# A change to a kernel

A Trainium2 kernel in raw Bass. Each change is traced through the code before it is run; then its result is given, and at the end why.

## The inputs

From the reference program:

~~~python
D_MODEL = 1024
BATCH = 1
SEQ = 256
DEPTH = 2
GRID_W = 64
CTX_LEN = 256
N_MIXERS = 2
NORM_EPS = 1e-6
DN_QK_HEADS = 8
DN_V_HEADS = 16
DN_HEAD_K = 128
DN_HEAD_V = 128
DN_KEY_DIM = DN_QK_HEADS * DN_HEAD_K
DN_VAL_DIM = DN_V_HEADS * DN_HEAD_V
DN_CONV_DIM = 2 * DN_KEY_DIM + DN_VAL_DIM
DN_CONV_K = 5
DN_CHUNK = 64
DN_IN_DIM = DN_CONV_DIM + DN_VAL_DIM + 4 * DN_V_HEADS
DT_MIN = 0.001
DT_MAX = 0.1
ATT_Q_HEADS = 8
ATT_KV_HEADS = 2
ATT_HEAD_DIM = 128
ATT_Q_DIM = ATT_Q_HEADS * ATT_HEAD_DIM
ATT_KV_DIM = ATT_KV_HEADS * ATT_HEAD_DIM
ATT_IN_DIM = ATT_Q_DIM + 2 * ATT_KV_DIM + ATT_Q_DIM
ATT_BLOCK = 128
ROPE_THETA = 10000.0
N_DN_LAYERS = (DEPTH + N_MIXERS - 1) // N_MIXERS
N_ATT_LAYERS = DEPTH // N_MIXERS
F32 = jnp.float32
DEPTH_2 = 1
SSM_INNER = D_MODEL
SSM_HEAD_DIM = 64
SSM_HEADS = SSM_INNER // SSM_HEAD_DIM
SSM_GROUPS = 2
SSM_STATE = 128
SSM_CONV = 5
SSM_CHUNK = 128
SSM_CONV_DIM = SSM_INNER + 2 * SSM_GROUPS * SSM_STATE
RWKV_DIM = D_MODEL // 2
def setup_inputs(seed=0):
    out = dict(first_inputs(seed))
    for name, value in second_inputs(seed + 1).items():
        if name != "x":
            out[name + "_2"] = value
    return out
def setup_inputs(seed=0):
    import zlib
    import numpy as np
    out = dict(_drawn_inputs(seed))
    spreads = {}
    factors = {'norm_g': 6.199,
     'dn_o_norm_g': 8.0,
     'att_q_norm_g': 8.0,
     'att_k_norm_g': 8.0,
     'ssm_conv_b_2': 3.872,
     'ssm_d_2': 25.423,
     'rwkv_w_up_2': 3.593,
     'rwkv_a0_2': 3.328,
     'rwkv_a_up_2': 5.298,
     'rwkv_k_k_2': 101.581,
     'rwkv_k_a_2': 2.794,
     'rwkv_ln_w_2': 4.522,
     'rwkv_ln_b_2': 22.853,
     'hgrn_norm_w_2': 3.966,
     'ssm_norm_w_2': 4.314,
     'norm2_w_2': 2.899}
    for name, (base, spread) in spreads.items():
        noise = np.random.default_rng([zlib.crc32(name.encode()), seed]).standard_normal(out[name].shape)
        drawn = base * np.exp(spread * noise) if base else spread * noise
        out[name] = __import__('jax').numpy.asarray(drawn.astype(out[name].dtype))
    for name, factor in factors.items():
        out[name] = (out[name] * factor).astype(out[name].dtype)
    return out
~~~

## The kernel

This version passes the check below. Parts that the changes do not touch are left out, as marked.

~~~python
import math
from contextlib import ExitStack, contextmanager
import numpy as np
import concourse.bass as bass
from concourse import mybir
F32 = mybir.dt.float32
ALU = mybir.AluOpType
ACT = mybir.ActivationFunctionType
AX = mybir.AxisListType
P = 128
D = 1024
KT = D // P
CTX = 256
SEQ = 256
TOK = CTX + SEQ
TT = TOK // P
CHUNK = 1024
SLOTS = 6
EPS = 1e-6
# ... lines 20 to 23 left out
ATT_Q = 8
ATT_KV = 2
# ... lines 26 to 32 left out
    half = s // 64 == t // 64
# ... lines 34 to 40 left out
    rot = np.zeros((P, P))
# ... lines 42 to 51 left out
    half = s // 64 == t // 64
# ... lines 53 to 78 left out
FF = 22
# ... lines 80 to 91 left out
class Chain:
    def __init__(self, eng, sem):
        self.eng, self.sem, self.n = eng, sem, {}
    def __call__(self, ins, event=None):
        event = event or self.sem
        ins.then_inc(event, 1)
        self.n[event.num] = self.n.get(event.num, 0) + 1
        self.eng.wait_ge(event, self.n[event.num])
def inverse_root(nc, pool, C, x, ready, done, n=1):
    pool.wait_ge(ready, n)
    nc.gpsimd.tensor_tensor(x, x, C("mhalf")[:, 0:1].to_broadcast(list(x.shape)), ALU.pow).then_inc(done, 1)
    pool.wait_ge(done, n)
def column_sums(nc, C, out, x, n):
    for i in range(n):
        last = nc.tensor.matmul(out[:, i:i + 1], x[:, P * i:P * i + P], C("ones")[:, 0:1], start=True, stop=True)
    return last
def spread(nc, C, out, cols, n):
    for i in range(n):
        last = nc.tensor.transpose(out[:, P * i:P * i + P], cols[:, i:i + 1].to_broadcast([P, P]), C("ident"))
    return last
# ... lines 112 to 115 left out
        self.turn = 0
# ... lines 117 to 120 left out
        self.turn = 1 - self.turn
# ... lines 122 to 136 left out
        self.at, self.set, self.ready, self.cleared = 0, 0, 0, 0
# ... lines 138 to 162 left out
    def turn(self, n):
        self.nc.sync.sem_clear(self.some(self.set, 0, n))
        self.set = 1 - self.set
        self.cleared = sets.taken
# ... lines 167 to 222 left out
        for at in range(self.part, self.part + count):
# ... lines 224 to 244 left out
    pairs = (count - 3) // 2
# ... lines 246 to 251 left out
def accumulate(nc, out, lhs, rhs):
    n = len(lhs)
    for k in range(n):
        last = nc.tensor.matmul(out, lhs[k], rhs[k], start=(k == 0), stop=(k == n - 1))
    return last
# ... lines 257 to 299 left out
            link(nc.vector.tensor_tensor(pick[:, :], C("ident")[:, 0:2], C("ident")[:, 32:34], ALU.add))
            link(nc.vector.tensor_tensor(pick[:, :], pick[:, :], C("ident")[:, 64:66], ALU.add))
            link(nc.vector.tensor_tensor(pick[:, :], pick[:, :], C("ident")[:, 96:98], ALU.add), s["picked"])
# ... lines 303 to 311 left out
        def _(pool):
            inverse_root(nc, pool, C, rs[:, 0:tiles], s["mean"], s["root"])
# ... lines 314 to 324 left out
        def _(pe):
            pe.wait_ge(s["added"], KT - 1)
            column_sums(nc, C, bank[0], sq[:, 0, :], tiles).then_inc(s["summed"], 1)
            pe.wait_ge(s["root"], 1)
            spread(nc, C, bank[1], rs, tiles).then_inc(s["spread"], 1)
# ... lines 330 to 340 left out
            link(nc.vector.tensor_scalar(rs[:, 0:tiles], bank[0][:, 0:tiles], 1.0 / D, EPS, ALU.mult, ALU.add), s["mean"])
# ... lines 342 to 347 left out
def linear(nc, st, bank, count, per_body, src, n_tok, evacuate, k_tiles=KT):
# ... lines 349 to 383 left out
G, NGC, BETA, NEG_EG, EG, BEND, GL = range(7)
# ... lines 385 to 458 left out
def delta_heads(nc, st, bank, banks, C, CS, u, sc, conv_cols, o_cols, gated, spare):
    order = ((0, 1, 2, 3), (1, 0, 3, 2))
    LAST, SCAN, REST = 1, ((0, 4, 4), (4, 4, 3), (4, 4, 3), (4, 4, 0)), 2
    with ExitStack() as es:
        sb = lambda name, shape: es.enter_context(nc.sbuf_tensor(name, shape, F32))
# ... lines 464 to 469 left out
        kn = sb("kn", [P, TOK])
        v_t = sb("v_t", [P, TT, 2, P])
# ... lines 472 to 477 left out
        zt = sb("zt", [P, 2, TOK])
        qkd = spare[:, 4:8, :]
        inv_t = sb("inv_t", [P, 4, TOK])
        half = lambda n: slice(64 * n, 64 * n + 64)
# ... lines 482 to 487 left out
        sums = lambda n, w: banks[:, n:n + 2, 0:w]
# ... lines 489 to 501 left out
        rc = sb("rc", [P, 2 * TT])
        short = es.enter_context(nc.sbuf_tensor("short", [P, 3 * P], mybir.dt.bfloat16))
        th = y
        sq = gram_kq[:, :, :].rearrange("p a t -> p (a t)")
# ... lines 506 to 509 left out
        def tile(a, t):
            return a[:, P * t:P * t + P]
# ... lines 512 to 514 left out
            def _(pool):
                nc.gpsimd.memset(raw[:, :, :, :], 0.0).then_inc(s["padded"], 1)
                nc.gpsimd.memset(inv_t[:, :, :], 0.0).then_inc(s["padded"], 1)
                pool.wait_ge(s["padded"], 2)
            @block.vector
            def _(dve):
                link = Chain(dve, s["dve_own"])
                for n, name in enumerate(("ident", "neg_f", "neg_b")):
                    link(nc.vector.tensor_copy(short[:, P * n:P * n + P], C(name)))
                for hb in range(2):
                    link(nc.vector.tensor_copy(eye[half(hb), :], C("ident")[half(hb), half(hb)]))
                link(nc.vector.tensor_copy(lower[:, :, :, half(0)], lower[:, :, :, half(1)]))
# ... lines 527 to 550 left out
            def gate(self, act, link, j):
                act.wait_ge(self.s["proj"], 5 + j)
                bank_m = self.places[(4 + j) % len(self.places)]
                link(nc.scalar.activation(self.zs[:, j, :], bank_m[:, :], ACT.Copy))
                link(nc.scalar.activation(zt[:, j, :], bank_m[:, :], ACT.Tanh, scale=0.5))
# ... lines 556 to 572 left out
            def mean(self, dve, link):
                dve.wait_ge(self.s["ssum"], 1)
                link(nc.vector.tensor_scalar(rc[:, :], bank[2][:, 0:2 * TT], 4 * EPS, None, ALU.add), self.s["mean"])
            def root(self, pool):
                inverse_root(nc, pool, C, rc[:, :], self.s["mean"], self.s["root"])
            def spread(self, pe):
                pe.wait_ge(self.s["root"], 1)
                for m in range(2):
                    spread(nc, C, bank[3 + m], rc[:, TT * m:TT * m + TT], TT).then_inc(self.s["spread"], 1)
            def scaled(self, dve, link):
                for m, (out, factor) in enumerate(((kn, 1.0), (qn, P ** -0.5))):
                    dve.wait_ge(self.s["spread"], m + 1)
                    link(nc.vector.scalar_tensor_tensor(out[:, :], y[:, m, :], factor, bank[3 + m][:, :], ALU.mult, ALU.mult),
                         self.s["kq_norm"])
# ... lines 587 to 627 left out
            def _(sp):
                st.ahead(sp, DN_GROUP, 0)
# ... lines 630 to 643 left out
            def _(pool):
                front.root(pool)
# ... lines 646 to 685 left out
        def body(n, offset, more=True):
# ... lines 687 to 692 left out
            with stage(nc, names + front_names) as (s, block):
                front = Front(s, zs_of[len(heads) % 2], hs_of[len(heads) % 2])
                @block.sync
                def _(sp):
                    if more:
                        st.ahead(sp, DN_GROUP, offset)
# ... lines 699 to 719 left out
                            mm = nc.tensor.transpose(tile(bank[2 * (c % 2) + c // 2], t), tile(a_t[:, c, :], t), C("ident"))
                        mm.then_inc(s["a_done"], 1)
                    for t in range(TT):
                        mm = nc.tensor.transpose(tile(bank[6], t), tile(kn, t), C("ident"))
                    mm.then_inc(s["turned"], 1)
                    for t in range(TT):
                        mm = nc.tensor.transpose(tile(bank[7], t), tile(y[:, 2, :], t), C("ident"))
# ... lines 727 to 734 left out
                    def turn(lv, d):
                        if lv:
                            pe.wait_ge(s["t_out"], 2 * (lv - 1) + d + 1)
                        for t in range(TT):
                            mm = nc.tensor.transpose(tile(bank[4 + d], t), inv[:, d, 2 * t:2 * t + 2, :].rearrange("p s e -> p (s e)"),
                                                     C("ident"))
                        mm.then_inc(s["t_turned"], 1)
# ... lines 742 to 762 left out
                                mm = nc.tensor.transpose(tile(bank[6], t), tile(y[:, 3, :], t), C("ident"))
# ... lines 764 to 842 left out
                            mm = nc.tensor.transpose(tile(bank[3 + j], t), od[:, 0, t, P * j:P * j + P], C("ident"))
                        mm.then_inc(s["o_turned"], 1)
                @block.scalar
                def _(act):
                    link = Chain(act, s["act_own"])
                    act.wait_ge(s["turned"], 1)
                    link(nc.scalar.activation(k_t[:, :, :], four(bank[6][:, :]), ACT.Copy), s["turned_out"])
                    def values(j):
                        act.wait_ge(s["turned"], j + 2)
# ... lines 852 to 869 left out
                    for step in range(TT):
                        for d in range(2 if step else 0):
                            r, t = 2 * step + d, order[d][step]
                            act.wait_ge(s["qs_done"], 2 * step)
                            for j in range(2):
                                link(nc.scalar.activation(tile(qs[:, d, :], j), tile(bank[1], 2 * d + j), ACT.Copy,
                                                          scale=col(EG, 2 * j + d, t)), s["qs_out"] if j else None)
# ... lines 877 to 879 left out
                        for d in range(2):
                            r, t = 2 * step + d, order[d][step]
                            for j in range(2):
                                link(nc.scalar.activation(tile(vn[:, d, :], j), tile(bank[2], 2 * d + j), ACT.Copy,
                                                          scale=col(BETA, 2 * j + d, t)),
                                     s["vn_ready"] if j and step == TT - 1 else None)
                                if step < TT - 1:
                                    link(nc.scalar.activation(tile(ve[:, d, :], j), tile(bank[2], 2 * d + j), ACT.Copy,
                                                              scale=col(BEND, 2 * j + d, t)), s["vn_ready"] if j else None)
# ... lines 889 to 898 left out
                    if more:
# ... lines 900 to 907 left out
                        act.wait_ge(s["z_ready"], 1)
# ... lines 909 to 911 left out
                def _(dve):
# ... lines 913 to 951 left out
                            link(nc.vector.scalar_tensor_tensor(zs[:, :, :], zt[:, :, :], 1.0, zs[:, :, :], ALU.add, ALU.mult), s["z_ready"])
# ... lines 953 to 968 left out
                    if more:
                        front.mean(dve, link)
# ... lines 971 to 974 left out
                    link(nc.vector.tensor_reduce(ms[:, :], o_sq.rearrange("p (a e) -> p a e", e=P), AX.X, ALU.add))
                    link(nc.vector.tensor_scalar(ms[:, :], ms[:, :], 1.0 / P, EPS, ALU.mult, ALU.add), s["o_mean"])
                    if more:
                        front.scaled(dve, link)
                        front.conv(dve, link, 3)
                        for c in range(4):
                            front.chain(dve, link, c)
                        front.silu(dve, link, 3)
                    for j in range(2):
                        dve.wait_ge(s["o_turned"], j + 1)
                        out = gated[:, bass.ds(n * 2 + j, 1), :].rearrange("p a t -> p (a t)")
# ... lines 986 to 1122 stand in the diff
ST = SEQ // P
RWKV_DECAY = 0.6065306597
RWKV_LN_EPS = 64e-5
def flat(a):
    return a.rearrange("p a b -> p (a b)")
def sigmoid_of_tanh(nc, out, th):
    return nc.vector.tensor_scalar(out, th, 0.5, 0.5, ALU.mult, ALU.add)
S_AC, S_DT = range(2)
S_PER_HEAD = 2 * 2 * ST
def ssd_steps(nc, bank, C, u, w_dt, dt_rows, a_rows, sc, tmp):
    n = ST * 32
    x, e, lg, gx, dt = (tmp[:, i, 0:n] for i in range(5))
# ... lines 1135 to 1138 left out
    with stage(nc, "raw x_ready e_ready ln_ready g_ready sums a_ready") as (s, block):
        @block.tensor
        def _(pe):
            for t in range(ST):
                for k in range(KT):
                    mm = nc.tensor.matmul(bank[0][:, 32 * t:32 * t + 32], u[:, k, CTX + P * t:CTX + P * t + P], w_dt[:, k, :],
# ... lines 1145 to 1156 left out
            mm.then_inc(s["sums"], 1)
        @block.scalar
        def _(act):
            link = Chain(act, s["act_own"])
            link(nc.scalar.activation(a_rows, a_rows, ACT.Exp), s["a_ready"])
            act.wait_ge(s["x_ready"], 1)
            link(nc.scalar.activation(e, gx, ACT.Exp), s["e_ready"])
            act.wait_ge(s["x_ready"], 2)
            link(nc.scalar.activation(gx, lg, ACT.Ln), s["ln_ready"])
        @block.vector
        def _(dve):
# ... lines 1168 to 1181 left out
            dve.wait_ge(s["sums"], 1)
# ... lines 1183 to 1185 left out
def ssd_conv(nc, st, bank, p, conv_cols, bias_cols, work, src, beside):
# ... lines 1187 to 1189 left out
        def _(pool):
            nc.gpsimd.memset(raw[:, :, :], 0.0).then_inc(s["padded"], 1)
            pool.wait_ge(s["padded"], 1)
    def body(i, offset):
        tile = lambda m: p[:, bass.ds(i * 6 + (8 + m), 1), :].rearrange("p a t -> p (a t)")
        with stage(nc, "kept conv tanh x_summed x_out") as (s, block):
            extra = Beside(nc, st, src, beside, 4, [bank[m][:, 0:SEQ] for m in range(4)], s, i)
            @block.sync
            def _(sp):
                st.ahead(sp, 4, offset)
            @block.tensor
            def _(pe):
                for _ in range(4):
                    extra.sum_tile(pe)
# ... lines 1204 to 1214 left out
            def _(dve):
# ... lines 1216 to 1218 left out
                def silu(m):
                    dve.wait_ge(s["tanh"], m + 1)
# ... lines 1221 to 1233 left out
def ssd_heads(nc, st, bank, C, cs, p, sc, d_cols, ys, work, src, beside):
    cb, x_t, e, m_t, xl, hs, th, z, dl = work
    wide = lambda a: a.rearrange("p (s t) -> p s t", s=2)
    with stage(nc, "cb_done turned out") as (s, block):
        @block.tensor
        def _(pe):
# ... lines 1240 to 1244 left out
            for t in range(ST):
                for k in range(KT):
                    mm = nc.tensor.transpose(bank[2 + 2 * t + k // 4][:, P * (k % 4):P * (k % 4) + P], p[:, 8 + k, P * t:P * t + P],
                                             C("ident"))
                    if k % 4 == 3:
                        mm.then_inc(s["turned"], 1)
        @block.scalar
        def _(act):
            link = Chain(act, s["act_own"])
            for n in range(4):
                act.wait_ge(s["turned"], n + 1)
                link(nc.scalar.activation(x_t[:, n // 2, 512 * (n % 2):512 * (n % 2) + 512], bank[2 + n][:, :], ACT.Copy))
        @block.vector
        def _(dve):
            link = Chain(dve, s["dve_own"])
            for g in range(2):
                dve.wait_ge(s["cb_done"], g + 1)
                for d in range(2):
                    link(nc.vector.tensor_tensor(cb[:, d, g, :], bank[g][:, :], cs(f"ssd_order{4 * d}", 4), ALU.mult))
    def col(hh, q, d, t):
        at = hh * S_PER_HEAD + q * 2 * ST + d * ST + t
        return hs[:, at:at + 1]
    heads = 4
    def body(i, offset):
# ... lines 1269 to 1271 left out
            def _(sp):
                st.ahead(sp, 4, offset)
# ... lines 1274 to 1357 left out
    over = lambda v, w: v.unsqueeze(2).to_broadcast([P, v.shape[1], w])
# ... lines 1359 to 1363 left out
        def _(pool):
            inverse_root(nc, pool, C, rc[:, 0:16], s["mean"], s["root"])
# ... lines 1366 to 1449 left out
            link(nc.vector.tensor_scalar(rc[:, 0:16], bank[0][:, 0:16], 1e-12, None, ALU.add), s["mean"])
# ... lines 1451 to 1465 left out
    half = lambda n: slice(64 * n, 64 * n + 64)
# ... lines 1467 to 1470 left out
    pair = lambda n, lo, hi: banks[:, n:n + 2, lo:hi]
# ... lines 1472 to 1476 left out
        def _(pool):
            nc.gpsimd.memset(m_t[:, :, :, :], 0.0).then_inc(s["clear"], 1)
            pool.wait_ge(s["clear"], 1)
        @block.vector
        def _(dve):
            every = cs("lev_b0", 2 * LEVELS).rearrange("p (d n e) -> p d n e", d=2, e=P)
            for hb in range(2):
                nc.vector.tensor_copy(lev[half(hb), 1], every[half(hb), 0, 0:levels, half(hb)]).then_inc(s["lev_in"], 1)
                nc.vector.tensor_copy(lev[half(hb), 0], every[half(hb), 1, 0:levels, half(hb)]).then_inc(s["lev_in"], 1)
                nc.vector.tensor_copy(eye[half(hb), :], C("ident")[half(hb), half(hb)]).then_inc(s["eye_in"], 1)
            dve.wait_ge(s["lev_in"], 4)
            dve.wait_ge(s["eye_in"], 2)
# ... lines 1489 to 1497 left out
            def _(sp):
                st.ahead(sp, 3, 3 * i)
# ... lines 1500 to 1528 left out
                def turned(out, x):
                    for t in range(ST):
                        mm = nc.tensor.transpose(out[:, P * t:P * t + P], x[:, P * t:P * t + P], C("ident"))
                    return mm
# ... lines 1533 to 1555 left out
                def turn(lv, d):
                    if lv:
                        pe.wait_ge(s["t_out"], 2 * (lv - 1) + d + 1)
                    for t in range(ST):
                        mm = nc.tensor.transpose(bank[4 + d][:, P * t:P * t + P],
                                                 inv[:, d, 2 * t:2 * t + 2, :].rearrange("p h e -> p (h e)"), C("ident"))
                    mm.then_inc(s["t_turned"], 1)
# ... lines 1563 to 1623 left out
                        nc.tensor.matmul(out, C("ident"), states[:, d, k - 1, :], start=True, stop=False)
# ... lines 1625 to 1751 left out
                    link(nc.vector.tensor_tensor(split(q_t[:, d, :]), have, split(kr[:, d, 1, :]), ALU.add), s["q_ready"])
# ... lines 1753 to 1770 left out
    over = lambda c: c.unsqueeze(2).to_broadcast([P, heads, 64])
# ... lines 1772 to 1774 left out
        def _(pool):
            inverse_root(nc, pool, C, st16[:, 0:16], s["mean"], s["root"])
# ... lines 1777 to 1804 left out
                    mm = nc.tensor.transpose(bank[m // 2][:, at:at + P], y[:, t, P * m:P * m + P], C("ident"))
# ... lines 1806 to 1816 left out
            link(nc.vector.tensor_scalar(st16[:, 0:16], st16[:, 0:16], 1.0 / 64, RWKV_LN_EPS, ALU.mult, ALU.add), s["mean"])
# ... lines 1818 to 1834 left out
                        mm = nc.tensor.transpose(bank[2 * d + m // 2][:, at:at + P], lf[:, d, t, P * m:P * m + P], C("ident"))
# ... lines 1836 to 1869 left out
def hgrn_heads(nc, st, bank, C, cs, p, lf, kf, w_cols, yh, work, src, beside):
    lfl, q2, kl, e, qe, ke, sc, tmp, it, ib, ob, osq, rc, gg, gt, wl = work
    d2 = lambda a: a.rearrange("p (d t) -> p d t", d=2)
    row = lambda src, i: src[:, bass.ds(i, 1), :].rearrange("p a t -> p (a t)")
    def body(i, offset):
        names = ("local sums exped pair scored masked added turned turned_out x_ready out o_in o_sq o_sum mean root "
                 "spread g_in tanh x_summed x_out")
        with stage(nc, names) as (s, block):
            extra = Beside(nc, st, src, beside, 6, [bank[4][:, 0:SEQ], bank[5][:, 0:SEQ]], s, i, half_tanh=True)
            @block.sync
            def _(sp):
                st.ahead(sp, 6, offset)
# ... lines 1882 to 1892 left out
            def _(pe):
                pe.wait_ge(s["local"], 4)
                for t in range(ST):
                    mm = nc.tensor.transpose(bank[6][:, P * t:P * t + P], it[:, P * t:P * t + P], C("ident"))
                mm.then_inc(s["turned"], 1)
                def sums(n):
                    if n >= 2:
                        pe.wait_ge(s["exped"], n - 1)
# ... lines 1901 to 1910 left out
                    mm.then_inc(s["sums"], 1)
                def scores(n, ks, qs):
# ... lines 1913 to 1921 left out
                for n in range(LEVELS):
# ... lines 1923 to 1925 left out
                    pe.wait_ge(s["pair"], n + 1)
                    scores(n + 1, ke[:, n % 2, :], qe[:, n % 2, :])
                pe.wait_ge(s["pair"], LEVELS + 1)
# ... lines 1929 to 1934 left out
                pe.wait_ge(s["turned_out"], 1)
# ... lines 1936 to 1942 left out
                column_sums(nc, C, bank[6], osq, ST).then_inc(s["o_sum"], 1)
                pe.wait_ge(s["root"], 1)
                spread(nc, C, bank[7], rc, ST).then_inc(s["spread"], 1)
            @block.scalar
            def _(act):
                link = Chain(act, s["act_own"])
                act.wait_ge(s["turned"], 1)
# ... lines 1950 to 1952 left out
                for n in range(LEVELS + 1):
                    act.wait_ge(s["sums"], n + 1)
                    if n >= 2:
                        act.wait_ge(s["pair"], n - 1)
# ... lines 1957 to 1962 left out
            def _(dve):
# ... lines 1964 to 1974 left out
                for n in range(LEVELS + 1):
                    dve.wait_ge(s["exped"], n + 1)
# ... lines 1977 to 1979 left out
                    link(nc.vector.tensor_tensor(ke[:, n % 2, :], kl[:, :], e[:, n % 2, :], ALU.mult), s["pair"])
# ... lines 1981 to 1995 left out
                dve.wait_ge(s["tanh"], 1)
# ... lines 1997 to 2001 left out
                link(nc.vector.tensor_scalar(rc[:, :], bank[6][:, 0:ST], 1.0 / P, EPS, ALU.mult, ALU.add), s["mean"])
                dve.wait_ge(s["spread"], 1)
# ... lines 2004 to 2006 left out
def start_loads(nc, pairs, sem):
# ... lines 2008 to 2014 left out
def load_all(nc, pairs, sem):
    finish_loads(nc, start_loads(nc, pairs, sem), sem)
def build(nc, a, out, col_at):
    with ExitStack() as top:
        used = {}
        def sb(name, shape, es=top):
            used[name] = used.get(name, 0) + 1
            return es.enter_context(nc.sbuf_tensor(f"{name}_{used[name]}", shape, F32))
        banks = top.enter_context(nc.psum_tensor("banks", [P, 8, 512], F32))
        bank = [banks[:, i, :] for i in range(8)]
# ... lines 2025 to 2029 left out
        cols = sb("cols", [P, a["cols"].shape[1]])
        st = Stream(nc, a["w"], w_ring, w_sems)
        def cc(name, n0=0, n1=None):
            lo, n = col_at[name]
            return cols[:, lo + n0:lo + (n if n1 is None else n1)]
# ... lines 2035 to 2043 left out
        with ExitStack() as es:
            const = sb("const_first", [P, len(FIRST_NAMES) * P], es)
            C, CS = tiles_of(FIRST_NAMES, const)
            gated = sb("gated", [P, 2 * KT, TOK], es)
            load_all(nc, [(h[:, :, :], a["h"].rearrange("p (k t) -> p k t", k=KT)), (cols[:, :], a["cols"]),
                          (base[:, :], a["const2"][:, 0:N_BASE * P]), (const[:, :], a["const"])], small)
            def modulate(layer, es2):
                with ExitStack() as e3:
# ... lines 2052 to 2055 left out
                    sq = sb("sq", [P, KT, TOK], e3)
                    rs = sb("rs", [P, TOK], e3)
                    gs = sb("gs", [P, KT, 2], e3)
                    with stage(nc, "th") as (s, block):
                        @block.scalar
                        def _(act):
                            nc.scalar.activation(sc_t[:, :, :].rearrange("p k c -> p (k c)"), cc("c"), ACT.Tanh, scale=0.5).then_inc(s["th"], 1)
                        @block.vector
                        def _(dve):
                            link = Chain(dve, s["dve_own"])
                            dve.wait_ge(s["th"], 1)
                            f = sc_t[:, :, :].rearrange("p k c -> p (k c)")
                            link(nc.vector.tensor_scalar(f, f, 0.5, 0.5, ALU.mult, ALU.add))
                            link(nc.vector.tensor_tensor(f, f, cc("c"), ALU.mult))
# ... lines 2070 to 2073 left out
            with ExitStack() as l0:
# ... lines 2075 to 2077 left out
                with ExitStack() as e3:
# ... lines 2079 to 2081 left out
                    load_all(nc, [(w_ab[:, :, :], a["w_ab"].rearrange("p (k c) -> p k c", k=KT)),
                                  (gate_rows[:, :, :].rearrange("p a c -> p (a c)"), a["rows"][:, 0:64].to_broadcast([P, 64]))], small)
                    delta_gates(nc, bank, C, u, w_ab, gate_rows[:, 0, :], gate_rows[:, 1, :], sc, tmp)
                with stage(nc, "half") as (s, block):
                    @block.vector
                    def _(dve):
                        nc.vector.tensor_scalar(o_cols[:, :], cc("dn_o"), 0.5, None, ALU.mult).then_inc(s["half"], 1)
                        dve.wait_ge(s["half"], 1)
                delta_heads(nc, st, bank, banks, C, CS, u, sc, cc("conv"), o_cols[:, 0:1], gated, h)
                load_all(nc, [(h[:, :, :], a["h"].rearrange("p (k t) -> p k t", k=KT))], small)
                residual_linear(nc, st, bank, 4, 4, gated, 16, h, mod, ((0, CTX, 1), (CTX, SEQ, 0)), 0)
            with ExitStack() as l1:
                mod = modulate(1, l1)
                pqz = sb("pqz", [P, 2 * ATT_Q, SEQ], l1)
                pkv = sb("pkv", [P, 2 * ATT_KV, TOK], l1)
                kf = sb("kf", [P, ATT_KV, TOK], l1)
                v_t = sb("v_t1", [P, ATT_KV, TT, P], l1)
                rope = sb("rope", [P, 2 * SEQ], l1)
                loads = start_loads(nc, [(rope[:, :], a["rope"])], small)
# ... lines 2101 to 2111 stand in the diff
                rs = sb("rs2", [P, TOK], e3)
                feature_norm(nc, bank, C, h, h, cc("final_g"), None, ((CTX, SEQ, 0),), sq, rs, None)
        latent = lambda k: u[:, k, CTX:TOK]
        ys = u[:, :, 0:CTX]
        spare = h[:, :, 0:CTX]
        yr = sb("yr", [P, RW, SEQ])
        def const_part(first, n, es2):
            at = SECOND_NAMES.index(first)
            part = sb("const_part", [P, n * P], es2)
            C, cs = tiles_of(SECOND_NAMES[at:at + n], part)
            return C, cs, (part[:, :], a["const2"][:, P * at:P * (at + n)])
        C, _ = tiles_of((), None)
        def norm(src, dst, g, first):
            with ExitStack() as e3:
                sq = sb("sq3", [P, KT, SEQ], e3)
                rs = sb("rs3", [P, SEQ], e3)
                feature_norm(nc, bank, C, src, dst, g, None, ((first, SEQ, 0),), sq, rs, None)
        norm(h, u, cc("norm1_w"), CTX)
        p_rw = p_hg = sb("p_next", [P, 16, SEQ])
        with ExitStack() as es:
            C2, cs, pair = const_part("ssd_order0", 8, es)
            p = sb("p_ssd", [P, 20, SEQ], es)
            sc = sb("sc_ssd", [P, SSM_HEADS, S_PER_HEAD], es)
            with ExitStack() as e3:
# ... lines 2136 to 2154 left out
        with ExitStack() as es:
            C2, cs, pair = const_part("rw0", 10, es)
# ... lines 2157 to 2161 left out
            with ExitStack() as e3:
# ... lines 2163 to 2167 left out
                rc = sb("rc_rw", [P, 32], e3)
# ... lines 2169 to 2185 left out
            with ExitStack() as e3:
                ln_rows = sb("ln_rows", [P, 2, 512], e3)
                sq = sb("sq_rw", [P, ST, 512], e3)
# ... lines 2189 to 2193 left out
        with ExitStack() as es:
            C2, cs, pair = const_part("hg_f0", 16, es)
            lf = sb("lf_hg", [P, 2, ST, 512], es)
            kf = sb("kf_hg", [P, 2, HG, SEQ], es)
# ... lines 2198 to 2215 left out
                def _(dve):
                    link = Chain(dve, s["dve_own"])
                    link(nc.vector.tensor_scalar(mixed, mixed, 0.5, None, ALU.mult))
                    for b in (1, 2):
                        link(nc.vector.scalar_tensor_tensor(mixed, gates[:, 8 * b:8 * b + 8, :], 0.5, mixed, ALU.mult, ALU.add))
# ... lines 2221 to 2230 left out
def swiglu(nc, st, bank, src, out, th):
    count = FF // 2
    st.begin(4)
    with stage(nc, "used tanh doubled done") as (s, block):
# ... lines 2235 to 2244 left out
        def scalar(act):
            def visit(g, h, r):
# ... lines 2247 to 2249 left out
                for m in range(2):
                    nc.scalar.activation(th[:, h, m, :], bank[4 * h + m][:, 0:SEQ], ACT.Tanh, scale=0.5).then_inc(s["tanh"], 1)
            walk(act, count, visit)
        def vector(dve):
            def visit(g, h, r):
                for m in range(2):
                    dve.wait_ge(s["tanh"], g * 2 + 2)
# ... lines 2257 to 2278 left out
        for t0, tn, c in streams:
# ... lines 2280 to 2291 left out
        def _(sp):
            sp.dma_start(out[:, 0:n].rearrange("p (k t) -> p k t", t=SEQ), src).then_inc(s["stored"], 16)
            sp.wait_ge(s["stored"], 16)
def fm(w, cols=None):
# ... lines 2296 to 2315 left out
        at = [1024 + P * h, P * h, 2048 + 2 * P * h, 2048 + 2 * P * h + P, 4096 + 2 * P * h, 4096 + 2 * P * h + P]
# ... lines 2317 to 2330 left out
    col_at, at = {}, 0
# ... lines 2332 to 2352 left out
    pairs = w_ff.transpose(0, 2, 1, 3).reshape(D, 2 * FF * P)
# ... lines 2354 to 2386 left out
~~~

## The check

Each version is built for the chip and then run in the instruction-level simulator with its race detector on. The run must end, and the outputs must be finite and agree with the reference within bounds. A version can fail by a data race, a semaphore race, a deadlock, NaN or inf, wrong values, a read of memory that it has not written, or a refusal by the build. The simulator fills memory that was never written with NaN and refuses most reads of bytes that still belong to an earlier tile.

## Change 1, to the kernel above

~~~diff
--- before.py
+++ after.py
@@ -986,137 +986,202 @@
                         link(nc.vector.scalar_tensor_tensor(out, bank[3 + j][:, :], o_cols, zs[:, j, :], ALU.mult, ALU.mult))
         st.bodies(QK_HEADS - 1, DN_GROUP, body)
         body(QK_HEADS - 1, 0, more=False)
-def attention_keys(nc, bank, C, pkv, kg, rope, kf, v_t, sq, rs):
-    with stage(nc, "sq sm kn rot turned mean root") as (s, block):
-        @block.gpsimd
-        def _(pool):
-            inverse_root(nc, pool, C, rs[:, 0:ATT_KV * TT], s["mean"], s["root"])
-        @block.scalar
-        def _(act):
-            link = Chain(act, s["act_own"])
-            for h in range(ATT_KV):
-                link(nc.scalar.activation(sq[:, TOK * h:TOK * h + TOK], pkv[:, h, :], ACT.Square), s["sq"])
-            for h in range(ATT_KV):
-                act.wait_ge(s["turned"], h + 1)
-                link(nc.scalar.activation(v_t[:, h, :, :], bank[4 + h][:, :].rearrange("p (t e) -> p t e", t=TT), ACT.Copy))
-        @block.tensor
-        def _(pe):
-            for h in range(ATT_KV):
-                for t in range(TT):
-                    mm = nc.tensor.transpose(bank[4 + h][:, P * t:P * t + P], pkv[:, ATT_KV + h, P * t:P * t + P], C("ident"))
-                mm.then_inc(s["turned"], 1)
-            pe.wait_ge(s["sq"], 2)
-            column_sums(nc, C, bank[7], sq, ATT_KV * TT).then_inc(s["sm"], 1)
-            pe.wait_ge(s["root"], 1)
-            for h in range(ATT_KV):
-                spread(nc, C, bank[h], rs[:, TT * h:TT * h + TT], TT).then_inc(s["sm"], 1)
-            for h in range(ATT_KV):
-                pe.wait_ge(s["kn"], h + 1)
-                nc.tensor.matmul(bank[2 + h][:, 0:SEQ], C("rot"), kf[:, h, CTX:TOK], start=True, stop=True).then_inc(s["rot"], 1)
-        @block.vector
-        def _(dve):
-            link = Chain(dve, s["dve_own"])
-            dve.wait_ge(s["sm"], 1)
-            link(nc.vector.tensor_scalar(rs[:, 0:ATT_KV * TT], bank[7][:, 0:ATT_KV * TT], 1.0 / P, EPS, ALU.mult, ALU.add), s["mean"])
-            for h in range(ATT_KV):
-                dve.wait_ge(s["sm"], h + 2)
-                link(nc.vector.scalar_tensor_tensor(kf[:, h, :], pkv[:, h, :], kg, bank[h][:, :], ALU.mult, ALU.mult), s["kn"])
-            for h in range(ATT_KV):
-                dve.wait_ge(s["rot"], h + 1)
-                link(nc.vector.tensor_tensor(rs[:, 0:SEQ], bank[2 + h][:, 0:SEQ], rope[:, SEQ:2 * SEQ], ALU.mult))
-                link(nc.vector.tensor_tensor(kf[:, h, CTX:TOK], kf[:, h, CTX:TOK], rope[:, 0:SEQ], ALU.mult))
-                link(nc.vector.tensor_tensor(kf[:, h, CTX:TOK], kf[:, h, CTX:TOK], rs[:, 0:SEQ], ALU.add))
-def attention_heads(nc, bank, C, pqz, qg, rope, kf, v_t, gated):
+def attention(nc, bank, C, pqz, pkv, qg, kg, rope, kf, v_t, gated):
+    pairs = ATT_Q // 2
     with ExitStack() as es:
         sb = lambda name, shape: es.enter_context(nc.sbuf_tensor(name, shape, F32))
-        q = sb("att_q", [P, 2, SEQ])
-        qsq = sb("att_qsq", [P, 2 * SEQ])
-        rs = sb("att_rs", [P, 2 * SEQ])
-        z = sb("att_z", [P, 2, SEQ])
-        zt = sb("att_zt", [P, 2, SEQ])
-        v = sb("att_v", [P, TT, P])
-        pr = sb("att_pr", [P, 4, TOK])
+        ksq = sb("att_ksq", [P, ATT_KV * TOK])
+        qsq = sb("att_qsq", [P, 2, 2 * SEQ])
+        rc = sb("att_rc", [P, ATT_KV * TT + 4])
+        rq = sb("att_rq", [P, 2, 4])
+        rt = sb("att_rt", [P, 2 * SEQ])
+        qc = sb("att_qc", [P, 2 * SEQ])
+        zt = sb("att_zt", [P, 2 * SEQ])
+        pr = sb("att_pr", [P, 2, 4, TOK])
         pt = sb("att_pt", [P, 2, TT, SEQ])
-        mx = sb("att_mx", [P, 4])
-        sm = sb("att_sm", [P, 4])
-        flat = lambda a: a[:, :, :].rearrange("p a t -> p (a t)")
+        mx = sb("att_mx", [P, 2, 4])
+        sm = sb("att_sm", [P, 2, 4])
         two = lambda a: a.rearrange("p (a t) -> p a t", a=2)
-        def body(i, kv):
-            names = "q_in q_sq q_sum q_norm q_rot q_ready scores negmax exped probs turned turned_out out z_ready mean root"
-            with stage(nc, names) as (s, block):
-                @block.gpsimd
-                def _(pool):
-                    inverse_root(nc, pool, C, rs[:, 0:4], s["mean"], s["root"])
-                @block.tensor
-                def _(pe):
-                    pe.wait_ge(s["q_sq"], 1)
-                    column_sums(nc, C, bank[2], qsq, 4).then_inc(s["q_sum"], 1)
-                    pe.wait_ge(s["root"], 1)
-                    spread(nc, C, bank[0], rs, 4).then_inc(s["q_sum"], 1)
-                    pe.wait_ge(s["q_norm"], 1)
-                    nc.tensor.matmul(bank[1][:, :], C("rot"), flat(q), start=True, stop=True).then_inc(s["q_rot"], 1)
-                    pe.wait_ge(s["q_ready"], 1)
+        q_of = lambda i: flat(pqz[:, 2 * i:2 * i + 2, :])
+        z_of = lambda i: flat(pqz[:, ATT_Q + 2 * i:ATT_Q + 2 * i + 2, :])
+        tile = lambda a, t: a[:, P * t:P * t + P]
+        angle = lambda n: rope[:, SEQ * n:SEQ * n + SEQ]
+        over = lambda a: a.unsqueeze(1).to_broadcast([P, 2, SEQ])
+        roots_of = lambda i: rq[:, i % 2, :] if i else rc[:, ATT_KV * TT:]
+        names = ("k_sq v_turned v_out sums mean root spread k_norm k_rot k_ready q_sq q_norm q_rot q_ready scores negmax exped probs "
+                 "turned turned_out out gated tanh")
+        with stage(nc, names) as (s, block):
+            @block.gpsimd
+            def _(pool):
+                inverse_root(nc, pool, C, rc[:, :], s["mean"], s["root"], 1)
+                for i in range(1, pairs):
+                    inverse_root(nc, pool, C, roots_of(i), s["mean"], s["root"], i + 1)
+            @block.tensor
+            def _(pe):
+                def query_sums(i):
+                    pe.wait_ge(s["q_sq"], i + 1)
+                    pe.wait_ge(s["q_ready"], i)
+                    column_sums(nc, C, bank[7], qsq[:, i % 2, :], 4).then_inc(s["sums"], 1)
+                def query_roots(i):
+                    pe.wait_ge(s["root"], i + 1)
+                    spread(nc, C, bank[7], roots_of(i), 4).then_inc(s["spread"], 1)
+                def query_turn(i):
+                    pe.wait_ge(s["q_norm"], i + 1)
+                    nc.tensor.matmul(bank[7][:, :], C("rot"), q_of(i), start=True, stop=True).then_inc(s["q_rot"], 1)
+                def scores(i, n):
+                    if n == 0:
+                        pe.wait_ge(s["q_ready"], i + 1)
+                    if i == 0 and n == 0:
+                        pe.wait_ge(s["k_ready"], ATT_KV)
+                    if i:
+                        pe.wait_ge(s["exped"], 4 * i + n - 3)
+                    nc.tensor.matmul(bank[n][:, :], tile(q_of(i), n), kf[:, i // 2, :], start=True, stop=True).then_inc(s["scores"], 1)
+                def turn(i, n):
+                    at = 4 * i + n
+                    pe.wait_ge(s["probs"], at + 1)
+                    if at >= 2:
+                        pe.wait_ge(s["turned_out"], at - 1)
+                    else:
+                        pe.wait_ge(s["v_out"], ATT_KV)
+                    for t in range(TT):
+                        mm = nc.tensor.transpose(tile(bank[4 + n % 2], t), tile(pr[:, i % 2, n, :], t), C("ident"))
+                    mm.then_inc(s["turned"], 1)
+                def outs(i, j):
+                    pe.wait_ge(s["turned_out"], 4 * i + 2 * j + 2)
+                    if i and j == 0:
+                        pe.wait_ge(s["gated"], i)
+                    accumulate(nc, bank[6][:, SEQ * j:SEQ * j + SEQ], [v_t[:, i // 2, t, :] for t in range(TT)],
+                               [pt[:, j, t, :] for t in range(TT)]).then_inc(s["out"], 1)
+                for h in range(ATT_KV):
+                    for t in range(TT):
+                        mm = nc.tensor.transpose(tile(bank[4 + h], t), tile(pkv[:, ATT_KV + h, :], t), C("ident"))
+                    mm.then_inc(s["v_turned"], 1)
+                pe.wait_ge(s["k_sq"], ATT_KV)
+                column_sums(nc, C, bank[7], ksq, ATT_KV * TT)
+                pe.wait_ge(s["q_sq"], 1)
+                column_sums(nc, C, bank[7][:, ATT_KV * TT:], qsq[:, 0, :], 4).then_inc(s["sums"], 1)
+                pe.wait_ge(s["root"], 1)
+                for h in range(ATT_KV + 1):
+                    spread(nc, C, bank[h], rc[:, TT * h:TT * h + TT], TT).then_inc(s["spread"], 1)
+                for h in range(ATT_KV):
+                    pe.wait_ge(s["k_norm"], h + 1)
+                    nc.tensor.matmul(bank[3][:, SEQ * h:SEQ * h + SEQ], C("rot"), kf[:, h, CTX:TOK], start=True,
+                                     stop=True).then_inc(s["k_rot"], 1)
+                query_turn(0)
+                query_sums(1)
+                for n in range(4):
+                    scores(0, n)
+                query_roots(1)
+                query_turn(1)
+                for i in range(pairs):
                     for n in range(4):
-                        nc.tensor.matmul(bank[n][:, :], q[:, n // 2, P * (n % 2):P * (n % 2) + P],
-                                         kf[:, bass.ds(kv, 1), :].rearrange("p a t -> p (a t)"),
-                                         start=True, stop=True).then_inc(s["scores"], 1)
+                        turn(i, n)
+                        if i + 1 < pairs:
+                            scores(i + 1, n)
+                        if i + 2 < pairs and n == 0:
+                            query_sums(i + 2)
+                        if i + 2 < pairs and n == 2:
+                            query_roots(i + 2)
+                    outs(i, 0)
+                    if i + 2 < pairs:
+                        query_turn(i + 2)
+                    outs(i, 1)
+            @block.scalar
+            def _(act):
+                link = Chain(act, s["act_own"])
+                def squared(i):
+                    if i >= 2:
+                        act.wait_ge(s["sums"], i - 1)
+                    link(nc.scalar.activation(qsq[:, i % 2, :], q_of(i), ACT.Square), s["q_sq"])
+                def gate(i):
+                    if i:
+                        act.wait_ge(s["gated"], i)
+                    link(nc.scalar.activation(zt[:, :], z_of(i), ACT.Tanh, scale=0.5), s["tanh"])
+                def exped(i, n):
+                    act.wait_ge(s["negmax"], 4 * i + n + 1)
+                    link(nc.scalar.activation(pr[:, i % 2, n, :], bank[n][:, :], ACT.Exp, bias=mx[:, i % 2, n:n + 1],
+                                              scale=P ** -0.5, accum_out=sm[:, i % 2, n:n + 1]), s["exped"])
+                def turned(i, n):
+                    act.wait_ge(s["turned"], 4 * i + n + 1)
+                    if i and n == 0:
+                        act.wait_ge(s["out"], 2 * i)
+                    t0 = P * (n % 2)
+                    link(nc.scalar.activation(pt[:, n // 2, :, t0:t0 + P], bank[4 + n % 2][:, :].rearrange("p (t e) -> p t e", t=TT),
+                                              ACT.Copy), s["turned_out"])
+                for h in range(ATT_KV):
+                    link(nc.scalar.activation(ksq[:, TOK * h:TOK * h + TOK], pkv[:, h, :], ACT.Square), s["k_sq"])
+                squared(0)
+                for h in range(ATT_KV):
+                    act.wait_ge(s["v_turned"], h + 1)
+                    link(nc.scalar.activation(v_t[:, h, :, :], bank[4 + h][:, :].rearrange("p (t e) -> p t e", t=TT), ACT.Copy), s["v_out"])
+                squared(1)
+                for n in range(4):
+                    exped(0, n)
+                for i in range(pairs):
+                    if i + 2 < pairs:
+                        squared(i + 2)
                     for n in range(4):
-                        pe.wait_ge(s["probs"], n + 1)
-                        if n >= 2:
-                            pe.wait_ge(s["turned_out"], n - 1)
-                        for t in range(TT):
-                            mm = nc.tensor.transpose(bank[4 + n % 2][:, P * t:P * t + P], pr[:, n, P * t:P * t + P], C("ident"))
-                        mm.then_inc(s["turned"], 1)
-                    for j in range(2):
-                        pe.wait_ge(s["turned_out"], 2 * j + 2)
-                        accumulate(nc, bank[6 + j][:, 0:SEQ], [v[:, t, :] for t in range(TT)],
-                                   [pt[:, j, t, :] for t in range(TT)]).then_inc(s["out"], 1)
-                @block.scalar
-                def _(act):
-                    link = Chain(act, s["act_own"])
-                    act.wait_ge(s["q_in"], 1)
-                    link(nc.scalar.activation(qsq[:, :], flat(q), ACT.Square), s["q_sq"])
-                    link(nc.scalar.activation(flat(zt), flat(z), ACT.Tanh, scale=0.5), s["z_ready"])
+                        turned(i, n)
+                        if i + 1 < pairs:
+                            exped(i + 1, n)
+                    gate(i)
+            @block.vector
+            def _(dve):
+                link = Chain(dve, s["dve_own"])
+                def mean(i):
+                    dve.wait_ge(s["sums"], i + 1)
+                    cols = 4 if i else ATT_KV * TT + 4
+                    link(nc.vector.tensor_scalar(roots_of(i) if i else rc[:, :], bank[7][:, 0:cols], 1.0 / P, EPS, ALU.mult, ALU.add), s["mean"])
+                def scaled(i):
+                    dve.wait_ge(s["spread"], ATT_KV + i + 1)
+                    link(nc.vector.scalar_tensor_tensor(q_of(i), q_of(i), qg, bank[7 if i else 2][:, :], ALU.mult, ALU.mult), s["q_norm"])
+                    link(nc.vector.tensor_tensor(two(qc[:, :]), two(q_of(i)), over(angle(0)), ALU.mult))
+                def roped(i):
+                    dve.wait_ge(s["q_rot"], i + 1)
+                    link(nc.vector.tensor_tensor(two(rt[:, :]), two(bank[7][:, :]), over(angle(1)), ALU.mult))
+                    link(nc.vector.tensor_tensor(q_of(i), qc[:, :], rt[:, :], ALU.add), s["q_ready"])
+                def negmax(i, n):
+                    dve.wait_ge(s["scores"], 4 * i + n + 1)
+                    m = mx[:, i % 2, n:n + 1]
+                    link(nc.vector.reduce_max(m, bank[n][:, :], AX.X))
+                    link(nc.vector.tensor_scalar(m, m, -P ** -0.5, None, ALU.mult), s["negmax"])
+                def probs(i, n):
+                    dve.wait_ge(s["exped"], 4 * i + n + 1)
+                    m = sm[:, i % 2, n:n + 1]
+                    link(nc.vector.reciprocal(m, m))
+                    link(nc.vector.tensor_scalar(pr[:, i % 2, n, :], pr[:, i % 2, n, :], m, None, ALU.mult), s["probs"])
+                mean(0)
+                for h in range(ATT_KV):
+                    dve.wait_ge(s["spread"], h + 1)
+                    link(nc.vector.scalar_tensor_tensor(kf[:, h, :], pkv[:, h, :], kg, bank[h][:, :], ALU.mult, ALU.mult), s["k_norm"])
+                scaled(0)
+                dve.wait_ge(s["k_rot"], ATT_KV)
+                for h in range(ATT_KV):
+                    link(nc.vector.tensor_tensor(rt[:, 0:SEQ], bank[3][:, SEQ * h:SEQ * h + SEQ], angle(1), ALU.mult))
+                    link(nc.vector.tensor_tensor(kf[:, h, CTX:TOK], kf[:, h, CTX:TOK], angle(0), ALU.mult))
+                    link(nc.vector.tensor_tensor(kf[:, h, CTX:TOK], kf[:, h, CTX:TOK], rt[:, 0:SEQ], ALU.add), s["k_ready"])
+                roped(0)
+                mean(1)
+                for n in range(4):
+                    negmax(0, n)
+                scaled(1)
+                for i in range(pairs):
                     for n in range(4):
-                        act.wait_ge(s["negmax"], n + 1)
-                        link(nc.scalar.activation(pr[:, n, :], bank[n][:, :], ACT.Exp, bias=mx[:, n:n + 1],
-                                                  scale=P ** -0.5, accum_out=sm[:, n:n + 1]), s["exped"])
-                    for n in range(4):
-                        act.wait_ge(s["turned"], n + 1)
-                        t0 = P * (n % 2)
-                        link(nc.scalar.activation(pt[:, n // 2, :, t0:t0 + P], bank[4 + n % 2][:, :].rearrange("p (t e) -> p t e", t=TT),
-                                                  ACT.Copy), s["turned_out"])
-                @block.vector
-                def _(dve):
-                    link = Chain(dve, s["dve_own"])
-                    link(nc.vector.tensor_copy(q[:, :, :], pqz[:, bass.ds(i * 2, 2), :]))
-                    link(nc.vector.tensor_copy(z[:, :, :], pqz[:, bass.ds(i * 2 + ATT_Q, 2), :]), s["q_in"])
-                    link(nc.vector.tensor_copy(v[:, :, :], v_t[:, bass.ds(kv, 1), :, :].rearrange("p a t e -> p (a t) e")))
-                    dve.wait_ge(s["q_sum"], 1)
-                    link(nc.vector.tensor_scalar(rs[:, 0:4], bank[2][:, 0:4], 1.0 / P, EPS, ALU.mult, ALU.add), s["mean"])
-                    dve.wait_ge(s["q_sum"], 2)
-                    link(nc.vector.scalar_tensor_tensor(flat(q), flat(q), qg, bank[0][:, :], ALU.mult, ALU.mult), s["q_norm"])
-                    dve.wait_ge(s["q_rot"], 1)
-                    link(nc.vector.tensor_tensor(two(rs[:, :]), two(bank[1][:, :]), rope[:, SEQ:2 * SEQ].unsqueeze(1).to_broadcast([P, 2, SEQ]), ALU.mult))
-                    link(nc.vector.tensor_tensor(q[:, :, :], q[:, :, :], rope[:, 0:SEQ].unsqueeze(1).to_broadcast([P, 2, SEQ]), ALU.mult))
-                    link(nc.vector.tensor_tensor(flat(q), flat(q), rs[:, :], ALU.add), s["q_ready"])
-                    for n in range(4):
-                        dve.wait_ge(s["scores"], n + 1)
-                        link(nc.vector.reduce_max(mx[:, n:n + 1], bank[n][:, :], AX.X))
-                        link(nc.vector.tensor_scalar(mx[:, n:n + 1], mx[:, n:n + 1], -P ** -0.5, None, ALU.mult), s["negmax"])
-                    dve.wait_ge(s["z_ready"], 1)
-                    link(nc.vector.scalar_tensor_tensor(flat(z), flat(zt), 1.0, flat(z), ALU.add, ALU.mult))
-                    for n in range(4):
-                        dve.wait_ge(s["exped"], n + 1)
-                        link(nc.vector.reciprocal(sm[:, n:n + 1], sm[:, n:n + 1]))
-                        link(nc.vector.tensor_scalar(pr[:, n, :], pr[:, n, :], sm[:, n:n + 1], None, ALU.mult), s["probs"])
-                    for j in range(2):
-                        dve.wait_ge(s["out"], j + 1)
-                        link(nc.vector.scalar_tensor_tensor(gated[:, bass.ds(i * 2 + j, 1), 0:SEQ].rearrange("p a t -> p (a t)"),
-                                                            bank[6 + j][:, 0:SEQ], 0.5, z[:, j, :], ALU.mult, ALU.mult))
-        with nc.Fori(0, ATT_Q // 4) as pair:
-            for half in range(2):
-                body(pair * 2 + half, pair)
+                        probs(i, n)
+                        if i == 0 and n == 1:
+                            roped(1)
+                        if i + 1 < pairs:
+                            negmax(i + 1, n)
+                        if i + 2 < pairs and n == 1:
+                            mean(i + 2)
+                    if i + 2 < pairs:
+                        scaled(i + 2)
+                        roped(i + 2)
+                    dve.wait_ge(s["tanh"], i + 1)
+                    link(nc.vector.scalar_tensor_tensor(z_of(i), zt[:, :], 1.0, z_of(i), ALU.add, ALU.mult))
+                    dve.wait_ge(s["out"], 2 * i + 2)
+                    link(nc.vector.scalar_tensor_tensor(gated[:, 2 * i:2 * i + 2, 0:SEQ], two(bank[6][:, :]), 0.5, two(z_of(i)), ALU.mult,
+                                                        ALU.mult), s["gated"])
 SSM_HEADS = 16
 RW = 4
 HG = 4
@@ -2101,11 +2166,7 @@
                 project(nc, st, bank, 4, 4, lambda k: u[:, k, CTX:TOK], SEQ, pqz)
                 project(nc, st, bank, 1, 4, lambda k: u[:, k, :], TOK, pkv)
                 finish_loads(nc, loads, small)
-                with ExitStack() as e3:
-                    sq = sb("sq1", [P, 2 * TOK], e3)
-                    rs = sb("rs1", [P, TOK], e3)
-                    attention_keys(nc, bank, C, pkv, cc("kg"), rope, kf, v_t, sq, rs)
-                attention_heads(nc, bank, C, pqz, cc("qg"), rope, kf, v_t, gated)
+                attention(nc, bank, C, pqz, pkv, cc("qg"), cc("kg"), rope, kf, v_t, gated)
                 residual_linear(nc, st, bank, 2, 4, gated, 8, h, mod, ((CTX, SEQ, 0),), CTX)
             with ExitStack() as e3:
                 sq = sb("sq2", [P, KT, TOK], e3)
~~~

### Trace

1. Hunk by hunk.
 - Removed: `attention_keys` and `attention_heads`, with their stages, the `nc.Fori` over pairs, and the copies `q`, `z`, `v`.
 - Added: `attention`, one stage for everything, unrolled with `pairs = 4`. Its SBUF tensors are `ksq`, `qsq`, `rc` (12 columns), `rq`, `rt`, `qc`, `zt`, `pr` (doubled), `pt`, `mx`, `sm`.
 - PSUM use: bank 7 for query sums, spread and rotation; banks 0 to 3 for key and first query spread, key rotation, then scores; banks 4 and 5 for transposes; bank 6 for the outputs.
 - Semaphores are the 23 names of `names`, counted cumulatively over the pairs.
 - Call site: two calls and `sq1`, `rs1` give way to `attention(...)`.

2. Names and shapes. `flat` is now the module function `a.rearrange("p a b -> p (a b)")`, looked up at call time. `q_of(i)` is `[P, 512]` from `pqz` rows 2i and 2i+1; `z_of(i)` uses rows 8+2i and 9+2i of 16. `roots_of(0)` is `rc[:, 8:]`, 4 wide. `projects` of `pqz` and `pkv` come before, and `finish_loads` covers `rope`. All are in range.

3. Space. The main old tensors take 28 KiB: q, qsq, rs, z, zt, v at 2 KiB each, pr and pt at 8 KiB each. The new ones take ksq 4, qsq 4, rt 2, qc 2, zt 2, pr 16, pt 8, which is 38 KiB, so growth is about 10 KiB. The widths of the constants are left out, so no total can be formed.

4. First sums in bank 7. PE waits `k_sq >= 2` and writes columns 0 to 7, then waits `q_sq >= 1` and writes columns 8 to 11, raising `sums` to 1. Does each later `start=True` spoil earlier columns? The Trainium skill's PSUM page says the first-matmul flag clears written bits and not data, and no column is accumulated twice. DVE `mean(0)` waits `sums >= 1`, reads 12 columns, and raises `mean` to 1. Pool raises `root` to 1. This closes.

5. Spread and key norm. PE waits `root >= 1` and fills banks 0, 1, 2 from `rc` columns 0-3, 4-7, 8-11, taking `spread` to 3. DVE waits 1 and 2 for the keys, then `scaled(0)` waits `ATT_KV + 0 + 1 = 3`. It overwrites `q_of(0)` in place. Can ACT still be squaring it? PE passed `q_sq >= 1` before `sums` reached 1, so that read is finished.

6. Key rotation and query turn 0. PE waits `k_norm >= 1`, `>= 2` and writes both halves of bank 3; DVE waits `k_rot >= 2` before reading, so PE and DVE do not meet in bank 3. `query_turn(0)` waits `q_norm >= 1` and writes bank 7, whose last reader `mean(0)` ended before `root` 1. `roped(0)` waits `q_rot >= 1` and raises `q_ready` to 1.

7. `query_sums(1)`: PE waits `q_sq >= 2` and `q_ready >= 1`, so the bank 7 read in `roped(0)` is over. `sums` becomes 2. ACT reaches `squared(1)` after the two `v_turned` copies, which need only PE's first transposes. DVE `mean(1)` waits `sums >= 2`; Pool takes `root` to 2.

8. Scores of pair 0. PE waits `q_ready >= 1` and `k_ready >= 2`. Are banks 0 to 3 free? Banks 0 and 1 were read before `k_norm` 2, bank 2 before `q_norm` 1, bank 3 before `k_ready` 2; all were waited for. `scores` reaches 4. DVE runs `negmax(0, 0..3)`, taking `negmax` to 4, and ACT runs `exped(0, 0..3)`, taking `exped` to 4. ACT's read of bank n follows DVE's `reduce_max` of bank n through `negmax`.

9. Roots and turn of query 1. PE `query_roots(1)` waits `root >= 2`, spreads into bank 7 and takes `spread` to 4. DVE `scaled(1)` waits `2 + 1 + 1 = 4` and takes `q_norm` to 2. PE `query_turn(1)` waits `q_norm >= 2`, writes bank 7 and takes `q_rot` to 2. `q_ready` is still 1, because `roped(1)` has not been issued.

10. Main loop, i = 0, n = 0, on PE. `turn(0, 0)` waits `probs >= 1` and `v_out >= 2`, writes bank 4, and raises `turned` to 1. Next is `scores(1, 0)`: the line `pe.wait_ge(s["q_ready"], i + 1)` under `if n == 0` asks for `q_ready >= 2`. Only after that comes `exped >= 1` and the matmul that raises `scores` to 5.

11. Main loop, i = 0, n = 0, on DVE. `probs(0, 0)` waits `exped >= 1`, raising `probs` to 1. `if i == 0 and n == 1: roped(1)` is false at n = 0. `if i + 1 < pairs: negmax(i + 1, n)` is true, so `negmax(1, 0)` runs, with `dve.wait_ge(s["scores"], 4 * i + n + 1)`, that is `scores >= 5`.

12. Who can raise each? Could anything else give the fifth `scores`? The only increment is in the matmul of PE's `scores`; four have been issued, and the fifth sits behind `q_ready >= 2`. Could anything else give the second `q_ready`? The only increment is the last line of `roped`; `roped(0)` gave 1 and `roped(1)` sits at n = 1 on DVE, behind `negmax(1, 0)`. PE waits for DVE and DVE waits for PE. Each wait holds its own stream, so no reordering can rescue it.

13. ACT and Pool in that state. ACT runs `squared(2)`, whose wait `sums >= 1` is met; it reads `q_of(2)` and writes `qsq[:, 0, :]`, which PE finished reading at `sums` 1. Then `turned(0, 0)` passes, and `exped(1, 0)` waits `negmax >= 5`, which DVE never raises. Pool waits `mean >= 3`. Neither raises `scores` or `q_ready`.

14. Later pairs, briefly. For i >= 1, `scaled(i + 1)` and `roped(i + 1)` of the next query come at the end of the preceding iteration: `roped(2)` closes i = 0 on DVE, before `negmax(2, 0)` in i = 1. PE issues `query_turn(2)` before `outs(0, 1)`, so that ordering is consistent. Only query 1 has its rotation placed after the first score wait that needs it.

15. Could another fault come before the stop? `tile(pr[:, 0, 0, :], t)` is read after `probs` 1; `sm` and `mx` are written before use. `rt` and `qc` are used by DVE alone, with a wait after each instruction. `squared(2)` is ordered by `sums`. Bank 7 passes between PE and DVE through `q_norm`, `q_rot`, `q_ready`, `sums`, `spread` and, by way of Pool, `root`. No race is seen in that prefix.

16. Weighing. The PE/DVE cycle is certain on every schedule and is met in the first trip of the main loop, before any output of attention. The space total stays open but nothing printed suggests a refusal. The forecast is a deadlock: `q_ready >= 2` on PE against `scores >= 5` on DVE.

Verdict before the run: it deadlocks (chance of passing: 2 in 100).

### Result

The version deadlocked.

~~~text
DeadlockException: Deadlock detected!
simulate(): machine quiescent with 10 timeline(s) still parked — deadlock:
  Core 0: PE waits for DVE, DVE waits for PE.
  The program has branches, so an instruction said to be still to come may never run.
  Core 0: PE is stuck at I-7102 (EventSemaphore, just before kernel.py:1038): q_ready (Sem185) is 1 and must be >= 2. DVE I-7499 (TensorTensor, kernel.py:1142) would add 1, but comes 7 instructions after I-7487, where DVE is stuck; 2 more instructions would add to it.
  Core 0: DVE is stuck at I-7487 (TensorReduce, kernel.py:1146): scores (Sem186) is 4 and must be >= 5. PE I-7103 (Matmult, kernel.py:1038) would add 1, but comes 1 instruction after I-7102, where PE is stuck; 11 more instructions would add to it.
  Core 0: SP is stuck at I-7691 (EventSemaphore, just before kernel.py:133): barrier_Pool_Activation_PE_DVE_SP_release (Sem97) is 0 and must be >= 1. PL I-7693 (EventSemaphore, just after kernel.py:102) would add 4, but comes 5 instructions after I-7028, where PL is stuck; 39 more instructions would add to it.
  Core 0: ACT is stuck at I-7322 (Activation, kernel.py:1102): negmax (Sem187) is 4 and must be >= 5.
~~~

## Trying a fix

Step 12 found this cycle: PE stands at `scores(1, 0)` with `q_ready` 1 of 2, DVE at `negmax(1, 0)` with `scores` 4 of 5. The condition `n == 1` puts `roped(1)` one trip late. A repair must run it before `negmax(1, 0)`.

~~~diff
--- before.py
+++ after.py
@@ -1169,5 +1169,5 @@
                     for n in range(4):
                         probs(i, n)
-                        if i == 0 and n == 1:
+                        if i == 0 and n == 0:
                             roped(1)
                         if i + 1 < pairs:
~~~

At n = 0, `roped(1)` needs `q_rot` 2, which `query_turn(1)` gives before PE enters its main loop, so `q_ready` reaches 2 and the fifth `scores` follows. Later queries are already roped one iteration ahead. Bank 7 still passes through `q_norm`, `q_rot`, `q_ready`, `sums`, `spread` and `root`; `rt` and `qc` stay on DVE. No count or space changes. The remaining risk is a value error or race in the later pairs, hidden so far; none is found in the printed waits. Chance of passing: 91 in 100.

The patched version passed the check.

The run confirms that `roped(1)` at n = 0 breaks the cycle and that the check finds no second fault in the later pairs; the patched version was not run on a chip. The patch cures the fault, since `q_ready` now reaches 2 ahead of DVE's wait on the fifth `scores`. It gives up only placing `roped(1)` behind `negmax(1, 0)` and `probs(0, 1)`. Directly after `scaled(1)`, before the loop, would also do.

## Why change 1 failed

The deciding rule comes from the code: each engine meets its waits in program order, and each increment needed lies behind the other engine's wait. Before the change, `body` held one pair: DVE finished that pair's rotation before its first `scores` wait, and no query of a later pair was interleaved. A chip would hang too (not run); the Trainium skill's page on debugging hangs lists an unsatisfiable set of semaphore waits as a cause.

The trace in hindsight. The forecast was right, and by the true cause. Steps 10 to 12 decided it, and they hold. The message also bears out step 13's ACT wait, `negmax >= 5`. Recounting gives 23 names, 28 and 38 KiB, and 16 score increments in all, which fits the fifth plus "11 more". The doubt left open in step 3, whether the SBUF total fits, is settled by the run: the kernel was built and simulated. Step 15's finding of no race in the prefix agrees with the run, which reported none before the stop, and with the pass of the patched version. The verdict rested on no left-out line.

To carry over. When per-item stages are merged into one software-pipelined stage with in-order engine streams, write out the first trip for each pair of engines, and check that every step, above all one placed apart from the regular pattern (here `roped(1)`), is issued before the first wait on its own engine that depends on it through another engine.
